# A change to a kernel

A Trainium2 kernel in raw Bass for eight cores. Each change is traced through the code before it is run; then its result is given, and at the end why.

## The inputs

From the reference program:

~~~python
D_MODEL = 2048
BATCH = 1
SEQ = 8192
DEPTH = 2
DEC_BATCH = 16
DEC_SEQ = 16
PAST_LEN = 1024
CHUNK = 64
N_MIXERS = 2
N_ATTN_LAYERS = (DEPTH + 1) // 2
N_CONV_LAYERS = DEPTH // 2
HEAD_DIM = 64
N_HEADS = D_MODEL // HEAD_DIM
N_KV_HEADS = 8
GROUP = N_HEADS // N_KV_HEADS
ATTN_WIDTH = N_HEADS * HEAD_DIM
KV_WIDTH = N_KV_HEADS * HEAD_DIM
WINDOW = 128
WIN_CHUNKS = WINDOW // CHUNK
ROT_DIM = HEAD_DIM // 4
ROPE_THETA = 500000.0
CONV_WIDTH = 31
CONV_CH = D_MODEL
LN_EPS = 1e-5
DEEPNORM_ALPHA = (2.0 * DEPTH) ** 0.25
DEEPNORM_BETA = (8.0 * DEPTH) ** -0.25
def setup_inputs(seed: int = 0) -> dict:
    key = jax.random.key(seed)
    ks = jax.random.split(key, 20)
    f32 = jnp.float32
    wc = min(WINDOW, PAST_LEN)
    nrm = lambda k, shape, s: jax.random.normal(k, shape, f32) * s
    return {
        'x_prompt': nrm(ks[0], (BATCH, SEQ, D_MODEL), 1.0),
        'x_sample': nrm(ks[1], (DEC_BATCH, DEC_SEQ, D_MODEL), 1.0),
        'cache_k': nrm(ks[2], (N_ATTN_LAYERS, DEC_BATCH, wc, N_KV_HEADS, HEAD_DIM), 1.0),
        'cache_v': nrm(ks[3], (N_ATTN_LAYERS, DEC_BATCH, wc, N_KV_HEADS, HEAD_DIM), 1.0),
        'state_conv': nrm(ks[4], (N_CONV_LAYERS, DEC_BATCH, CONV_WIDTH - 1, CONV_CH), 0.5),
        'attn_w_in': nrm(ks[5], (N_ATTN_LAYERS, D_MODEL, 2 * ATTN_WIDTH + 2 * KV_WIDTH), D_MODEL ** -0.5),
        'attn_sink': nrm(ks[6], (N_ATTN_LAYERS, N_HEADS), 0.5),
        'attn_w_out': nrm(ks[7], (N_ATTN_LAYERS, ATTN_WIDTH, D_MODEL), DEEPNORM_BETA * ATTN_WIDTH ** -0.5),
        'conv_w_in': nrm(ks[8], (N_CONV_LAYERS, D_MODEL, 3 * CONV_CH), D_MODEL ** -0.5),
        'conv_w_dw': nrm(ks[9], (N_CONV_LAYERS, CONV_WIDTH, CONV_CH), CONV_WIDTH ** -0.5),
        'conv_b_dw': nrm(ks[10], (N_CONV_LAYERS, CONV_CH), 0.02),
        'conv_ln_g': 1.0 + nrm(ks[11], (N_CONV_LAYERS, CONV_CH), 0.02),
        'conv_ln_b': nrm(ks[12], (N_CONV_LAYERS, CONV_CH), 0.02),
        'conv_w_out': nrm(ks[13], (N_CONV_LAYERS, CONV_CH, D_MODEL), DEEPNORM_BETA * CONV_CH ** -0.5),
        'post_ln_g': 1.0 + nrm(ks[14], (DEPTH, D_MODEL), 0.02),
        'post_ln_b': nrm(ks[15], (DEPTH, D_MODEL), 0.02),
    }
~~~

## The kernel

This version passes the check below. Parts that the changes do not touch are left out, as marked.

~~~python
import numpy as np
import concourse.bass as bass
import concourse.mybir as mybir
from concourse.bass_utils import run_bass_kernel_spmd
from contextlib import ExitStack
F32 = mybir.dt.float32
BF = mybir.dt.bfloat16
AF = mybir.ActivationFunctionType
OP = mybir.AluOpType
NCORES = 8
ALPHA = float((2.0 * 2) ** 0.25)
EPS = 1e-5
NEG = -30000.0
NSLOT = 1280
NU = 288
NC = 280
NE = 7
GATE_BLOCKS = ((128, 512), (640, 512), (1152, 128))
RANGES = ((0, 92), (92, 92), (184, 88))
TILES_C = [(i, i * 128, 128) for i in range(1, 10)]
TILES_E = [(0, 0), (0, 1), (1, 0), (1, 1), None, (2, 0), (2, 1), (3, 0), (3, 1)]
def conv_order(ct):
    if ct == 0:
        return [(p, r) for r in range(3) for p in "abg"]
    if ct == 15:
        return [("a", 0), ("b", 0), ("a", 1), ("b", 1), ("c", 0), ("a", 2), ("c", 1), ("b", 2), ("c", 2), ("c", 3),
                ("g", 0), ("g", 1), ("g", 2)]
    return [("a", 0), ("b", 0), ("g", 0), ("a", 1), ("c", 0), ("b", 1), ("g", 1), ("c", 1), ("a", 2), ("c", 2),
            ("b", 2), ("c", 3), ("g", 2)]
def qk_schedule():
    out, pending, n, f = [], [], 0, 0
    for wb in range(5):
        for i in (range(1, 10) if wb < 4 else range(10)):
            out.append(("group", n, wb, i))
            pending.append((n, wb, i))
            n += 1
            if len(pending) == 5:
                out.append(("flush", f, [(s,) + p for s, p in enumerate(pending[:3])]))
                f += 1
                del pending[:3]
        while pending:
            out.append(("flush", f, [(s,) + p for s, p in enumerate(pending[:3])]))
            f += 1
            del pending[:3]
    return out
# ... lines 46 to 58 left out
def build_nc():
    nc = bass.Bass("TRN2", target_bir_lowering=False)
    pe, act, dve, pool, sp = nc.tensor, nc.scalar, nc.vector, nc.gpsimd, nc.sync
    def din(name, shape):
        return nc.dram_tensor(name, list(shape), F32, kind="ExternalInput").ap()
    def dout(name, shape):
        return nc.dram_tensor(name, list(shape), F32, kind="ExternalOutput").ap()
# ... lines 66 to 95 left out
    x1s = nc.dram_tensor("x1s", [1152, 2048], F32, kind="Internal").ap()
    top = {"at": 16512}
    def sb(name, shape, dt, at=None):
        size = int(np.prod(shape[1:])) * (4 if dt == F32 else 2)
        size = (size + 31) // 32 * 32
        if at is None:
            at = top["at"]
            top["at"] = at + size
        return nc.alloc_sbuf_tensor_at(name, list(shape), dt, offset=at), at + size
# ... lines 105 to 124 left out
    TOP = 229368 // 32 * 32
# ... lines 126 to 165 left out
    rstdc, p = sb("rstdc", [128, 1], F32, p)
# ... lines 167 to 170 left out
    r4, sq = [], []
# ... lines 172 to 194 left out
    Cn, pe0 = sb("Cn", [128, 16, 4, NC], BF, base)
# ... lines 196 to 217 left out
    Wk = [Wk0[:, i, :] for i in range(6)] + [Wk6[:, i, :] for i in range(3)] + [Wk9[:, i, :] for i in range(7)]
    zt = [sb("zt0", [128, 16, 128], F32, p)[0], sb("zt1", [128, 16, 128], F32, pz)[0]]
# ... lines 220 to 222 left out
    lnGe, p = sb("lnGe", [128, 2048], F32, oW)
    mr4 = []
# ... lines 225 to 229 left out
    lnBe, p = sb("lnBe", [128, 2048], F32, pe0)
    x32e = []
# ... lines 232 to 236 left out
    stte, p = sb("stte", [128, 4, 6], F32, p)
    mve, p = sb("mve", [128, 2], F32, p)
    sde, p = sb("sde", [128, 1], F32, p)
    rstde, p = sb("rstde", [128, 1], F32, p)
    assert p <= TOP - 12288
    def ps(es, name, shape, dt):
        return es.enter_context(nc.psum_tensor(name, list(shape), dt))
    with ExitStack() as es:
        psT = [ps(es, "psT%d" % i, [128, 2048], BF) for i in range(2)]
    with ExitStack() as es:
        psA = [ps(es, "psA%d" % i, [128, 512], F32) for i in range(3)]
        psQ = [ps(es, "psQ%d" % i, [128, 512], BF) for i in range(3)]
    with ExitStack() as es:
        pS = [ps(es, "pS%d" % i, [128, 1024], F32) for i in range(2)]
        pO = [ps(es, "pO%d" % i, [128, 512], F32) for i in range(2)]
        pD = [ps(es, "pD%d" % i, [128, 512], F32) for i in range(2)]
    with ExitStack() as es:
        pC = [ps(es, "pC%d" % i, [128, 512], F32) for i in range(6)]
        pT = ps(es, "pT", [128, 2048], BF)
    with ExitStack() as es:
        pa = [ps(es, "pa%d" % i, [128, 512], F32) for i in range(2)]
        pb = [ps(es, "pb%d" % i, [128, 512], F32) for i in range(2)]
        pg = [ps(es, "pg%d" % i, [128, 512], F32) for i in range(2)]
        pc = [ps(es, "pc%d" % i, [128, 512], F32) for i in range(2)]
    with ExitStack() as es:
        pst = [None] * 4
        for s in (2, 3, 0, 1):
            pst[s] = [ps(es, "pst%d_%d" % (s, i), [128, 512], F32) for i in range(2)]
    with ExitStack() as es:
        ps(es, "pst23", [128, 2048], F32)
        pU = ps(es, "pU", [64, 2048], F32)
    with ExitStack() as es:
        pE = [ps(es, "pE%d" % i, [128, 512], F32) for i in range(8)]
    def sem(name):
        return nc.alloc_semaphore(name=name)
    const_ld, lnc_ld, lne_ld, v_ld, st_ld, wp_ld = (
        sem(x) for x in ("const_ld", "lnc_ld", "lne_ld", "vc_ld", "st_ld", "wp_ld"))
    xb_ld = [sem("xb_ld%d" % i) for i in range(2)]
    wa_ld = [sem("wa_ld%d" % i) for i in range(3)]
    wo_ld = [sem("wo_ld%d" % i) for i in range(4)]
    ck_ld = [sem("ck_ld%d" % i) for i in range(2)]
    xc_ld = [sem("xc_ld%d" % i) for i in range(3)]
    xe_ld = [sem("xe_ld%d" % i) for i in range(3)]
    cw_ld = [sem("cw_ld%d" % i) for i in range(2)]
    co_ld = [sem("co_ld%d" % i) for i in range(5)]
# ... lines 282 to 291 left out
    S_pe, P_act, PV_pe, ckT_pe, ckT_dve = (sem(x) for x in ("S_pe", "P_act", "PV_pe", "ckT_pe", "ckT_dve"))
    den_dve, rcp_dve, ln_act, rcp_act, og_dve, att_pool = (
        sem(x) for x in ("den_dve", "rcp_dve", "ln_act", "rcp_act", "og_dve", "att_pool"))
    yc_pe, zc_dve, stc_dve, sdc_act, nc_dve = (sem(x) for x in ("yc_pe", "zc_dve", "stc_dve", "sdc_act", "normc_dve"))
    ye_pe, ze_dve, ste_dve, sde_act, ne_dve = (sem(x) for x in ("ye_pe", "ze_dve", "ste_dve", "sde_act", "norme_dve"))
    x1b_act, x1T_pe, x1T_act = sem("x1b_act"), sem("x1T_pe"), sem("x1T_act")
    stT_pe, stT_dve = sem("stT_pe"), sem("stT_dve")
    a_pe, b_pe, g_pe, sig_act, sg_act, u_dve, fix_pool = (
        sem(x) for x in ("a_pe", "b_pe", "g_pe", "sig_act", "sg_act", "u_dve", "fix_pool"))
    e_pool, conv_pe, c_act, s1_dve, s2_dve = (sem(x) for x in ("e_pool", "conv_pe", "c_act", "s1_dve", "s2_dve"))
    sum_pe, m2_act, var_dve, sdv_act, r_dve, mr_dve = (
        sem(x) for x in ("sum_pe", "m2_act", "var_dve", "sdv_act", "r_dve", "mr_dve"))
    zm_dve, zs_dve, zs_pool, sw_act, h_pool = (sem(x) for x in ("zm_dve", "zs_dve", "zs_pool", "sw_act", "h_pool"))
    ut_pe, ut_act = sem("ut_pe"), sem("ut_act")
    QK = qk_schedule()
    NQ = 46
    FLUSH_OF = {p[1]: e[1] for e in QK if e[0] == "flush" for p in e[2]}
    EVAC_BEFORE = {}
    done = 0
    for e in QK:
        if e[0] == "flush":
            EVAC_BEFORE[e[1]] = done
            done += len(e[2])
    N_EVAC, N_FLUSH = done, len(EVAC_BEFORE)
    GROUPS_THROUGH = [9, 18, 27, 36, 46, 56, 68, 80, 92, 104]
    ITEMS = attn_items()
    NI = len(ITEMS)
    def phases(ap, n):
        return ap[:, 0:4 * n].rearrange("p (s t) -> p s t", s=4)
    def xe_loaded(n):
        return 16 * (n // 3 + 1) + (16 if n % 3 == 1 and n >= 4 else 0)
    def sync_engine():
        for dst, src in ((ident32[:], identd), (cosT[:].rearrange("p a b -> p (a b)"), cosd),
# ... lines 325 to 328 left out
        sp.dma_start(out=nk_p[0:64, :], in_=t32[0][64:128, :]).then_inc(kv_st, 16)
        sp.wait_ge(rot_dve, 46)
        sp.dma_start(out=nk_p[64:128, :], in_=t32[1][0:64, :]).then_inc(kv_st, 16)
# ... lines 332 to 334 left out
        sp.dma_start(out=nv_p[0:64, :], in_=t32[0][64:128, :]).then_inc(kv_st, 16)
        sp.wait_ge(vtail_dve, 2)
        sp.dma_start(out=nv_p[64:128, :], in_=t32[1][0:64, :]).then_inc(kv_st, 16)
# ... lines 338 to 344 left out
        sp.wait_ge(kv_st, 128)
        sp.dma_start(out=lnGc[:], in_=plgd[0]).then_inc(lnc_ld, 16)
        sp.dma_start(out=lnBc[:], in_=plbd[0]).then_inc(lnc_ld, 16)
        def load_xc(n):
            i = TILES_C[n][0]
            sp.dma_start(out=x32c[n % 3][:], in_=xcat[i * 128:(i + 1) * 128, :]).then_inc(xc_ld[n % 3], 16)
        for n in range(3):
            load_xc(n)
        for n in range(9):
            sp.wait_ge(nc_dve, n + 1)
            sp.dma_start(out=x1s[n * 128:(n + 1) * 128, :], in_=x32c[n % 3][:]).then_inc(x1_st[n % 3], 16)
            if n + 3 < 9:
# ... lines 357 to 361 left out
        for ct in range(16):
# ... lines 363 to 369 left out
            for b in range(4):
                sp.wait_ge(c_act, 4 * ct + b + 1)
                for s in range(4):
                    sp.dma_start(out=Cn[32 * b:32 * b + 32, ct, s, :], in_=cst[b][32 * s:32 * s + 32, :]
                                 ).then_inc(c_st[b], 16)
        sp.wait_ge(g_pe, 48)
        sp.dma_start(out=lnGe[:], in_=plgd[1]).then_inc(lne_ld, 16)
        def load_xe(n):
            if TILES_E[n] is None:
                sp.dma_start(out=x32e[n % 3][0:16, :], in_=x1s[1088:1104, :]).then_inc(xe_ld[n % 3], 16)
                sp.dma_start(out=x32e[n % 3][16:32, :], in_=x1s[1120:1136, :]).then_inc(xe_ld[n % 3], 16)
            else:
                s, half = TILES_E[n]
                r0 = 64 + s + 512 * half
                sp.dma_start(out=x32e[n % 3][:], in_=x1s[r0:r0 + 509:4, :]).then_inc(xe_ld[n % 3], 16)
        def store_y(n):
            sp.wait_ge(ne_dve, n + 1)
            if TILES_E[n] is None:
                sp.dma_start(out=y_s[0], in_=x32e[n % 3][0:16, :]).then_inc(y_st[n % 3], 16)
                sp.dma_start(out=y_s[1], in_=x32e[n % 3][16:32, :]).then_inc(y_st[n % 3], 16)
            else:
                s, half = TILES_E[n]
                r0 = s + 512 * half
                sp.dma_start(out=y_p[r0:r0 + 509:4, :], in_=x32e[n % 3][:]).then_inc(y_st[n % 3], 16)
        sp.wait_ge(conv_pe, 64)
        load_xe(0)
        sp.wait_ge(sum_pe, 4)
        load_xe(1)
        sp.dma_start(out=lnBe[:], in_=plbd[1]).then_inc(lne_ld, 16)
        sp.wait_ge(ut_act, 1)
        for s in range(4):
            t0 = 1 if s < 2 else 0
# ... lines 402 to 408 left out
        for n in range(9):
            store_y(n)
            if n + 3 < 9:
                sp.wait_ge(y_st[n % 3], xe_loaded(n))
                load_xe(n + 3)
        sp.wait_ge(kv_st, 128)
        sp.wait_ge(cache_st, 96)
        sp.wait_ge(ut_st, 192)
        for i in range(3):
            sp.wait_ge(y_st[i], xe_loaded(6 + i))
    def pe_project(n, out, lhsT, rhs, done_sem):
        for kk in range(16):
            ins = pe.matmul(out, lhsT=lhsT(kk), rhs=rhs(kk), start=(kk == 0), stop=(kk == 15))
        ins.then_inc(done_sem, 1)
    def tensor_engine():
# ... lines 424 to 436 left out
        def group(g, lhsT, rhs, cols=512):
            if g >= 3:
                pe.wait_ge(proj_act, g - 2)
            for kk in range(16):
                ins = pe.matmul(psA[g % 3][:, 0:cols], lhsT=lhsT(kk), rhs=rhs(kk), start=(kk == 0), stop=(kk == 15))
            ins.then_inc(proj_pe, 1)
# ... lines 443 to 526 left out
        def x1_transposes(n):
            pe.wait_ge(x1b_act, n + 1)
            if n >= 1:
                pe.wait_ge(x1T_act, n)
            for kk in range(16):
                ins = pe.transpose(out=pT[:, kk * 128:(kk + 1) * 128], in_=x1b[:, kk * 128:(kk + 1) * 128],
                                   identity=identb[:])
            ins.then_inc(x1T_pe, 1)
        g = 0
        for n, (i, c0, m) in enumerate(TILES_C):
            for cg in range(4):
                if n == 0:
                    pe.wait_ge(wo_ld[cg], 16)
                if g >= 6:
                    pe.wait_ge(zc_dve, g - 5)
                W = Wc[cg] if cg < 3 else W4c
                for kk in range(16):
                    ins = pe.matmul(pC[g % 6][0:m, :], lhsT=B1[:, kk, c0:c0 + m], rhs=W[:, kk, :],
                                    start=(kk == 0), stop=(kk == 15))
                ins.then_inc(yc_pe, 1)
                g += 1
            if n >= 1:
                x1_transposes(n - 1)
        pp = {"a": (pa, a_pe, u_dve, 0), "b": (pb, b_pe, sig_act, 1), "g": (pg, g_pe, sg_act, 2)}
        def project(ct, part, r):
            it = 3 * ct + r
            p, made, free, col = pp[part]
            t0, n = RANGES[r]
            if it >= 2:
                pe.wait_ge(free, it - 1)
            for kk in range(16):
                ins = pe.matmul(phases(p[it % 2], n), lhsT=cw[ct % 2][:, kk, col * 128:(col + 1) * 128],
                                rhs=x1T[:, kk, :, t0:t0 + n], start=(kk == 0), stop=(kk == 15))
            ins.then_inc(made, 1)
        def depthwise(k):
            ct, b = k // 4, k % 4
            if b == 0:
                pe.wait_ge(up_ld[ct % 3], 256 * (ct // 3 + 1))
            pe.wait_ge(e_pool, k + 1)
            if k >= 2:
                pe.wait_ge(s1_dve, k - 1)
            for j in range(9):
                ins = pe.matmul(pc[k % 2][:, 0:NC], lhsT=E4[k % NE][:, 4 * (8 - j):4 * (8 - j) + 4, :],
                                rhs=Up[ct % 3][:, b, j:j + NC], start=(j == 0), stop=(j == 8))
            ins.then_inc(conv_pe, 1)
        pe.wait_ge(yc_pe, 36)
        pe.wait_ge(zc_dve, 36)
        for ct in range(16):
            pe.wait_ge(cw_ld[ct % 2], 16 * (ct // 2 + 1))
            for part, r in conv_order(ct):
# ... lines 577 to 586 left out
                if part == "c":
                    if ct == 1 and r == 0:
                        pe.wait_ge(stT_dve, 1)
                    depthwise(4 * (ct - 1) + r)
# ... lines 591 to 594 left out
        pe.wait_ge(s2_dve, 65)
        pe.wait_ge(sg_act, 48)
        for s in range(4):
            pe.matmul(pst[s][0][:, 0:NC], lhsT=pmask[:, s, :], rhs=S1[:], start=True, stop=True)
            pe.matmul(pst[s][1][:, 0:NC], lhsT=pmask[:, s, :], rhs=S2[:], start=True, stop=True).then_inc(sum_pe, 1)
        pe.wait_ge(mr_dve, 2)
        for ct in range(16):
            ins = pe.transpose(out=pU[:, ct * 128:(ct + 1) * 128], in_=utail[:, ct, :], identity=ident32[:])
        ins.then_inc(ut_pe, 1)
        pe.wait_ge(mr_dve, 4)
        for n, tile in enumerate(TILES_E):
            m = 32 if tile is None else 128
            if n == 1:
                pe.wait_ge(ut_act, 1)
            for cg in range(4):
                if n >= 2:
                    pe.wait_ge(ze_dve, 4 * (n - 2) + cg + 1)
                for kk in range(16):
                    if n == 0 and cg == 0 and kk in (0, 6, 9, 12, 14):
                        pe.wait_ge(co_ld[(0, 6, 9, 12, 14).index(kk)], 16)
                    if cg == 0 and kk % 4 == 0:
                        pe.wait_ge(h_pool, 4 * n + (kk // 4 + 1 if tile is not None else 4))
                    if tile is None:
                        h = hs[:, kk, :]
                    else:
                        s, half = tile
                        h = G4[:, kk, s, 8 + 128 * half:136 + 128 * half]
                    ins = pe.matmul(pE[4 * (n % 2) + cg][0:m, :], lhsT=h, rhs=Wk[kk][:, cg * 512:(cg + 1) * 512],
                                    start=(kk == 0), stop=(kk == 15))
                ins.then_inc(ye_pe, 1)
    def scalar_engine():
        act.wait_ge(const_ld, 160)
        act.activation(out=esk[:], in_=esk[:], func=AF.Exp).then_inc(esk_act, 1)
        for i in range(0, 10, 2):
            act.wait_ge(xT_pe, i + 1)
            act.activation(out=B1[:, :, i * 128:(i + 1) * 128], in_=psT[0][:].rearrange("p (k n) -> p k n", k=16),
                           func=AF.Copy).then_inc(xT_act, 1)
        for n in range(NQ):
            act.wait_ge(proj_pe, n + 1)
            if n >= 2:
                act.wait_ge(q16_pool, n - 1)
            act.activation(out=t32[n % 2][:], in_=psA[n % 3][:], func=AF.Copy).then_inc(proj_act, 1)
        for i in range(10):
            g = NQ + i
            act.wait_ge(proj_pe, g + 1)
            act.activation(out=V[:, i, :], in_=psA[g % 3][:], func=AF.Copy).then_inc(proj_act, 1)
        g = NQ + 10
        for gt in range(16):
            for c0, n in GATE_BLOCKS:
                act.wait_ge(proj_pe, g + 1)
                act.activation(out=SG[:, gt, c0 - 128:c0 - 128 + n], in_=psA[g % 3][:, 0:n],
                               func=AF.Silu).then_inc(proj_act, 1)
                g += 1
        def numerators(k):
            _, _, _, bcol, jj, nq, _ = ITEMS[k]
            n4 = 4 * nq
            pv = pS[k % 2][:].rearrange("p (h c) -> p h c", h=2)
            act.wait_ge(S_pe, k + 1)
            if k >= 2:
                act.wait_ge(PV_pe, k - 1)
            act.activation(out=P1[k % 2][:, 0:2 * n4].rearrange("p (h c) -> p h c", h=2), in_=pv[:, :, 0:n4],
                           func=AF.Exp, bias=kmA[:, bcol:bcol + 1], scale=0.125)
            act.activation(out=P2[k % 2][:, 0:2 * n4].rearrange("p (h c) -> p h c", h=2), in_=pv[:, :, 256:256 + n4],
                           func=AF.Exp, bias=kmB[:, bcol:bcol + 1], scale=0.125).then_inc(P_act, 1)
        act.wait_ge(q16_pool, NQ)
        act.wait_ge(kv_st, 128)
        numerators(0)
        for k in range(NI):
            if k + 1 < NI:
                numerators(k + 1)
            if k % 2 == 1:
                n4 = 4 * ITEMS[k][5]
                act.wait_ge(den_dve, k + 1)
                act.wait_ge(og_dve, k)
                act.activation(out=rD[:, 0:n4], in_=Dsb[:, 0:n4], func=AF.Ln).then_inc(ln_act, 1)
                act.wait_ge(ln_act, k // 2 + 1)
                act.activation(out=rD[:, 0:n4], in_=rD[:, 0:n4], func=AF.Exp, scale=-1.0).then_inc(rcp_act, 1)
        def x1_cast(n):
            act.wait_ge(nc_dve, n + 1)
            if n >= 1:
                act.wait_ge(x1T_pe, n)
            act.activation(out=x1b[:], in_=x32c[n % 3][:], func=AF.Copy).then_inc(x1b_act, 1)
        def x1_deviation(n):
            act.wait_ge(stc_dve, 4 * n + 2)
            act.activation(out=sdc[:], in_=mvc[:, 1:2], func=AF.Sqrt, bias=epst[:], scale=1.0).then_inc(sdc_act, 1)
        def x1_evac(n):
            pv = pT[:].rearrange("p (k t s) -> p k s t", k=16, s=4)
            act.wait_ge(x1T_pe, n + 1)
            if n == 0:
                act.activation(out=x1T[:, :, :, 0:24], in_=pv[:, :, :, 8:32], func=AF.Copy).then_inc(x1T_act, 1)
            elif n < 8:
                t0 = 24 + 32 * (n - 1)
                act.activation(out=x1T[:, :, :, t0:t0 + 32], in_=pv, func=AF.Copy).then_inc(x1T_act, 1)
            else:
                act.activation(out=x1T[:, :, :, 248:264], in_=pv[:, :, :, 0:16], func=AF.Copy)
                act.activation(out=x1T[:, :, :, 264:268], in_=pv[:, :, :, 16:20], func=AF.Copy)
                act.activation(out=x1T[:, :, :, 268:272], in_=pv[:, :, :, 24:28], func=AF.Copy).then_inc(x1T_act, 1)
        for n in range(8):
            x1_deviation(n)
# ... lines 694 to 696 left out
        def half_tanh(ct, r):
            it = 3 * ct + r
            n = 4 * RANGES[r][1]
            act.wait_ge(b_pe, it + 1)
            if it >= 2:
                act.wait_ge(u_dve, it - 1)
            act.activation(out=sig[it % 2][:, 0:n], in_=pb[it % 2][:, 0:n], func=AF.Tanh, scale=0.5).then_inc(sig_act, 1)
        def gate(ct, r):
            it = 3 * ct + r
            t0, n = RANGES[r]
            act.wait_ge(g_pe, it + 1)
            act.activation(out=G4[:, ct, :, t0:t0 + n], in_=phases(pg[it % 2], n), func=AF.Silu).then_inc(sg_act, 1)
        def depthwise_out(k):
            act.wait_ge(conv_pe, k + 1)
            if k >= 4:
                act.wait_ge(c_st[k % 4], 64 * (k // 4))
            act.activation(out=cst[k % 4][:], in_=pc[k % 2][:, 0:NC], func=AF.Identity, bias=bpoly[:, k:k + 1], scale=1.0)
            if k >= 2:
                act.wait_ge(s2_dve, k)
            act.activation(out=sq[k % 2][:], in_=pc[k % 2][:, 0:NC], func=AF.Square, bias=bpoly[:, k:k + 1],
                           scale=1.0).then_inc(c_act, 1)
        for ct in range(16):
            for part, r in conv_order(ct):
                if part == "b":
                    half_tanh(ct, r)
                elif part == "g":
                    gate(ct, r)
                    if ct == 0 and r == 0:
                        x1_cast(8)
                    if ct == 0 and r == 1:
                        x1_evac(8)
                elif part == "c":
                    depthwise_out(4 * (ct - 1) + r)
        for b in range(4):
            depthwise_out(60 + b)
        def squared_mean(s):
            act.wait_ge(sum_pe, s + 1)
            act.activation(out=m2[s][:], in_=pst[s][0][:, 0:NC], func=AF.Square, scale=1.0 / 2048).then_inc(m2_act, 1)
        def swish(n):
            for q in range(4):
                if TILES_E[n] is None:
                    if q == 0:
                        act.wait_ge(zs_dve, 8)
                elif n == 0:
                    act.wait_ge(zs_dve, q + 1)
                else:
                    act.wait_ge(zs_pool, 4 * (n - 1 - (n > 4)) + q + 1)
                w = 64 if TILES_E[n] is None else 128
                for ct in range(4 * q, 4 * q + 4):
                    ins = act.activation(out=zt[n % 2][:, ct, 0:w], in_=zt[n % 2][:, ct, 0:w], func=AF.Silu,
                                         bias=clb[:, ct:ct + 1], scale=clg[:, ct:ct + 1])
                ins.then_inc(sw_act, 1)
        def deviation(s):
            act.wait_ge(var_dve, s + 1)
            act.activation(out=m2[s][:], in_=r4[s][:], func=AF.Sqrt, bias=epst[:], scale=1.0).then_inc(sdv_act, 1)
        def y_deviation(n):
            m = 32 if TILES_E[n] is None else 128
            act.wait_ge(ste_dve, 4 * n + 2)
            act.activation(out=sde[0:m, :], in_=mve[0:m, 1:2], func=AF.Sqrt, bias=epst[0:m, :],
                           scale=1.0).then_inc(sde_act, 1)
        squared_mean(0)
        for s in range(1, 4):
            squared_mean(s)
            deviation(s - 1)
        deviation(3)
        swish(0)
        act.wait_ge(ut_pe, 1)
        act.activation(out=ut_sb[:], in_=pU[:], func=AF.Copy, scale=0.5).then_inc(ut_act, 1)
        swish(1)
        for n in range(9):
            y_deviation(n)
            if n + 2 < 9:
                swish(n + 2)
    def vector_tail(n, m, banks, zb, lnG, lnB, stt, mv, sd, rstd, made, xld, xld_at, ln_ld, z_dve, st_dve,
                    sd_act, norm_dve):
        for cg in range(4):
            dve.wait_ge(made, 4 * n + cg + 1)
            if cg == 0:
                dve.wait_ge(xld, xld_at)
                if n >= 1:
                    dve.wait_ge(norm_dve, n)
            cs = slice(cg * 512, (cg + 1) * 512)
            dve.scalar_tensor_tensor(out=zb[0:m, cs], in0=zb[0:m, cs], scalar=ALPHA, in1=banks[cg][0:m, :],
                                     op0=OP.mult, op1=OP.add).then_inc(z_dve, 1)
            dve.wait_ge(z_dve, 4 * n + cg + 1)
            ins = dve.bn_stats(out=stt[0:m, cg, :], in_=zb[0:m, cs])
        ins.then_inc(st_dve, 1)
        dve.wait_ge(st_dve, 4 * n + 1)
        dve.bn_aggr(out=mv[0:m, :], in_=stt[0:m, :, :].rearrange("p a b -> p (a b)")).then_inc(st_dve, 1)
        dve.wait_ge(st_dve, 4 * n + 2)
        if n == 0:
            dve.wait_ge(ln_ld, 32)
        dve.scalar_tensor_tensor(out=zb[0:m, :], in0=zb[0:m, :], scalar=mv[0:m, 0:1], in1=lnG[0:m, :],
                                 op0=OP.subtract, op1=OP.mult).then_inc(st_dve, 1)
        dve.wait_ge(sd_act, n + 1)
        dve.reciprocal(out=rstd[0:m, :], in_=sd[0:m, :]).then_inc(st_dve, 1)
        dve.wait_ge(st_dve, 4 * n + 4)
        dve.scalar_tensor_tensor(out=zb[0:m, :], in0=zb[0:m, :], scalar=rstd[0:m, 0:1], in1=lnB[0:m, :],
                                 op0=OP.mult, op1=OP.add).then_inc(norm_dve, 1)
    def vector_engine():
        dve.wait_ge(const_ld, 160)
        dve.tensor_copy(out=identb[:], in_=ident32[:])
        for s in range(4):
            dve.memset(pmask[:, s, :], 0.0)
            dve.tensor_scalar(out=cmask[32 * s:32 * s + 32, :], in0=ident32[32 * s:32 * s + 32, 32 * s:32 * s + 32],
                              scalar1=0.5, scalar2=None, op0=OP.mult)
        dve.memset(epst[:], EPS)
        dve.memset(onesb[:], 1.0).then_inc(const_dve, 1)
        dve.wait_ge(const_dve, 1)
# ... lines 806 to 813 left out
        for ev in QK:
            if ev[0] == "group":
                _, n, wb, i = ev
                xv = t32[n % 2][:].rearrange("p (h d) -> p h d", d=64)
                x1, x2 = xv[:, :, 0:8], xv[:, :, 8:16]
                cb = cosT[:, i, :].unsqueeze(1).broadcast_to([128, 8, 8])
                sn = sinT[:, i, :].unsqueeze(1).broadcast_to([128, 8, 8])
                dve.wait_ge(proj_act, n + 1)
# ... lines 822 to 828 left out
                dve.tensor_tensor(out=x1, in0=rv[0], in1=rv[1], op=OP.subtract)
                dve.tensor_tensor(out=x2, in0=rv[2], in1=rv[3], op=OP.add).then_inc(rot_dve, 1)
            else:
                _, f, batch = ev
# ... lines 833 to 843 left out
        for k in range(NI):
            _, _, _, _, jj, nq, qc0 = ITEMS[k]
            n4 = 4 * nq
            if k == 40:
                for b in range(2):
                    dve.wait_ge(ckT_pe, b + 1)
                    dve.tensor_copy(out=KTc[:, :, b, :],
                                    in_=pS[1][:, 0:256].bitcast(BF).rearrange("p (c n) -> p c n", c=4)).then_inc(ckT_dve, 1)
            esb = esk[:, jj * 4:(jj + 1) * 4].unsqueeze(2).broadcast_to([128, 4, nq])
            dve.wait_ge(PV_pe, k + 1)
            if k == 0:
                dve.wait_ge(esk_act, 1)
            dve.tensor_tensor(out=Dsb[:, 0:n4].rearrange("p (g q) -> p g q", g=4),
                              in0=pD[k % 2][:, 0:n4].rearrange("p (g q) -> p g q", g=4), in1=esb,
                              op=OP.add).then_inc(den_dve, 1)
            if k % 2 == 0:
                dve.wait_ge(den_dve, k + 1)
                dve.reciprocal(out=rD[:, 0:n4], in_=Dsb[:, 0:n4]).then_inc(rcp_dve, 1)
                dve.wait_ge(rcp_dve, k // 2 + 1)
            else:
                dve.wait_ge(rcp_act, k // 2 + 1)
            if k >= 1:
                dve.wait_ge(att_pool, k)
            dve.tensor_tensor(out=og[:, 0:n4], in0=pO[k % 2][:, 0:n4], in1=rD[:, 0:n4], op=OP.mult).then_inc(og_dve, 1)
        for n, (i, c0, m) in enumerate(TILES_C):
            vector_tail(n, m, [pC[(4 * n + cg) % 6] for cg in range(4)], x32c[n % 3], lnGc, lnBc, sttc, mvc, sdc,
                        rstdc, yc_pe, xc_ld[n % 3], 16 * (n // 3 + 1), lnc_ld, zc_dve, stc_dve, sdc_act, nc_dve)
        def gated(ct, r):
            it = 3 * ct + r
            t0, n = RANGES[r]
            a, s = phases(pa[it % 2], n), phases(sig[it % 2], n)
            U = Ust[ct % 2]
            dve.wait_ge(a_pe, it + 1)
            dve.wait_ge(sig_act, it + 1)
            if r == 0 and ct >= 2:
                dve.wait_ge(up_ld[(ct - 2) % 3], 256 * ((ct - 2) // 3 + 1))
            if r < 2:
                ins = dve.scalar_tensor_tensor(out=U[:, :, t0:t0 + n], in0=s, scalar=1.0, in1=a, op0=OP.add, op1=OP.mult)
            else:
                for c0, d0, w in ((0, 184, 80), (80, 272, 4), (84, 284, 4)):
                    dve.scalar_tensor_tensor(out=U[:, :, d0:d0 + w], in0=s[:, :, c0:c0 + w], scalar=1.0,
                                             in1=a[:, :, c0:c0 + w], op0=OP.add, op1=OP.mult)
                ins = dve.scalar_tensor_tensor(out=utail[:, ct, :].rearrange("p (s t) -> p s t", s=4),
                                               in0=s[:, :, 72:88], scalar=1.0, in1=a[:, :, 72:88],
                                               op0=OP.add, op1=OP.mult)
            ins.then_inc(u_dve, 1)
        def sums(k):
            dve.wait_ge(c_act, k + 1)
            if k >= 1:
                dve.wait_ge(s2_dve, k + 1)
            dve.scalar_tensor_tensor(out=S1[:], in0=pc[k % 2][:, 0:NC], scalar=bpoly[:, k:k + 1], in1=S1[:],
                                     op0=OP.add, op1=OP.add).then_inc(s1_dve, 1)
            dve.tensor_tensor(out=S2[:], in0=S2[:], in1=sq[k % 2][:], op=OP.add).then_inc(s2_dve, 1)
        for ct in range(16):
            for part, r in conv_order(ct):
                if part == "b":
                    if ct == 0 and r == 2:
                        dve.wait_ge(stT_pe, 1)
                        dve.tensor_scalar(out=stT[:].rearrange("p c n -> p (c n)"), in0=pT[:, 0:1024], scalar1=2.0,
                                          scalar2=None, op0=OP.mult).then_inc(stT_dve, 1)
                        dve.memset(S1[:], 0.0)
                        dve.memset(S2[:], 0.0).then_inc(s2_dve, 1)
# ... lines 906 to 912 left out
        def variance(s):
            dve.wait_ge(m2_act, s + 1)
            dve.scalar_tensor_tensor(out=r4[s][:], in0=pst[s][1][:, 0:NC], scalar=1.0 / 2048, in1=m2[s][:],
                                     op0=OP.mult, op1=OP.subtract).then_inc(var_dve, 1)
        def statistics(s):
            dve.wait_ge(sdv_act, s + 1)
            dve.reciprocal(out=r4[s][:], in_=m2[s][:]).then_inc(r_dve, 1)
            dve.wait_ge(r_dve, s + 1)
            dve.scalar_tensor_tensor(out=mr4[s][:], in0=pst[s][0][:, 0:NC], scalar=1.0 / 2048, in1=r4[s][:],
                                     op0=OP.mult, op1=OP.mult).then_inc(mr_dve, 1)
        def scaled(n):
            z = zt[n % 2]
            if n >= 2:
                dve.wait_ge(h_pool, 4 * (n - 1))
            if TILES_E[n] is None:
                for s in range(4):
                    dve.tensor_tensor(out=z[:, :, 16 * s:16 * s + 16], in0=Cn[:, :, s, 264:280],
                                      in1=r4[s][:, 264:280].unsqueeze(1).broadcast_to([128, 16, 16]),
                                      op=OP.mult).then_inc(zm_dve, 1)
                dve.wait_ge(zm_dve, 4 * (n + 1))
                for s in range(4):
                    dve.tensor_tensor(out=z[:, :, 16 * s:16 * s + 16], in0=z[:, :, 16 * s:16 * s + 16],
                                      in1=mr4[s][:, 264:280].unsqueeze(1).broadcast_to([128, 16, 16]),
                                      op=OP.subtract).then_inc(zs_dve, 1)
                return
            s, half = TILES_E[n]
            fs = slice(128 * half, 128 * half + 128)
            for q in range(4):
                cs = slice(4 * q, 4 * q + 4)
                if n == 0:
                    for b in range(4):
                        dve.wait_ge(c_st[b], 64 * (4 * q + 4))
                dve.tensor_tensor(out=z[:, cs, :], in0=Cn[:, cs, s, fs],
                                  in1=r4[s][:, fs].unsqueeze(1).broadcast_to([128, 4, 128]),
                                  op=OP.mult).then_inc(zm_dve, 1)
                if n == 0:
                    dve.wait_ge(zm_dve, q + 1)
                    dve.tensor_tensor(out=z[:, cs, :], in0=z[:, cs, :],
                                      in1=mr4[s][:, fs].unsqueeze(1).broadcast_to([128, 4, 128]),
                                      op=OP.subtract).then_inc(zs_dve, 1)
        dve.wait_ge(s2_dve, 65)
        variance(0)
        variance(1)
        statistics(0)
        dve.wait_ge(mr_dve, 1)
        scaled(0)
        variance(2)
        variance(3)
        for s in range(1, 4):
            statistics(s)
        dve.wait_ge(mr_dve, 4)
        scaled(1)
        for n, tile in enumerate(TILES_E):
            if n + 2 < 9:
                scaled(n + 2)
            vector_tail(n, 32 if tile is None else 128, pE[4 * (n % 2):4 * (n % 2) + 4], x32e[n % 3], lnGe, lnBe, stte,
                        mve, sde, rstde, ye_pe, xe_ld[n % 3], xe_loaded(n), lne_ld, ze_dve, ste_dve, sde_act, ne_dve)
    def load_wa(wb):
        pool.dma_start(out=Wc[wb % 3][:], in_=wina[:, wb * 512:(wb + 1) * 512].rearrange("(k p) n -> p k n", p=128)
                       ).then_inc(wa_ld[wb % 3], 16)
    def load_cw(ct):
        pool.dma_start(out=cw[ct % 2][:], in_=cwin[:, ct * 384:(ct + 1) * 384].rearrange("(k p) n -> p k n", p=128)
                       ).then_inc(cw_ld[ct % 2], 16)
    def load_cout(k, dst, k0, k1):
        pool.dma_start(out=dst, in_=cwout[k0 * 128:k1 * 128, :].rearrange("(k p) n -> p k n", p=128)
                       ).then_inc(co_ld[k], 16)
    def gpsimd_engine():
        for wb in range(3):
            load_wa(wb)
# ... lines 982 to 1017 left out
        pool.dma_start(out=st16[:], in_=stpd).then_inc(st_ld, 16)
        pool.wait_ge(yc_pe, 36)
        load_cw(1)
        pool.dma_start(out=wpoly[:].rearrange("p a b -> p (a b)"), in_=wpolyd).then_inc(wp_ld, 16)
        def bands(ct):
            for k in range(4 * ct, 4 * ct + 4):
                if k >= NE:
                    pool.wait_ge(conv_pe, k - NE + 1)
                pool.tensor_tensor(out=E4[k % NE][:], in0=cmask[:].unsqueeze(1).broadcast_to([128, 36, 32]),
                                   in1=wpoly[:, k, :].unsqueeze(2).broadcast_to([128, 36, 32]),
                                   op=OP.mult).then_inc(e_pool, 1)
# ... lines 1029 to 1035 left out
        for ct in range(16):
            U = Ust[ct % 2]
# ... lines 1038 to 1046 left out
                pool.wait_ge(g_pe, 3 * ct + 3)
                if ct + 2 < 16:
                    load_cw(ct + 2)
                else:
                    load_cout(1, Wk6[:], 6, 9)
                if ct == 2:
                    load_cout(0, Wk0[:], 0, 6)
                bands(ct + 1)
        pool.wait_ge(g_pe, 48)
        load_cout(2, Wk9[:, 0:3, :], 9, 12)
        load_cout(3, Wk9[:, 3:5, :], 12, 14)
        load_cout(4, Wk9[:, 5:7, :], 14, 16)
        def centred(n):
            s, half = TILES_E[n]
            for q in range(4):
                cs = slice(4 * q, 4 * q + 4)
                pool.wait_ge(zm_dve, 4 * n + q + 1)
                pool.tensor_tensor(out=zt[n % 2][:, cs, :], in0=zt[n % 2][:, cs, :],
                                   in1=mr4[s][:, 128 * half:128 * half + 128].unsqueeze(1).broadcast_to([128, 4, 128]),
                                   op=OP.subtract).then_inc(zs_pool, 1)
        def gate_out(n):
            z = zt[n % 2]
            for q in range(4):
                if TILES_E[n] is None:
                    pool.wait_ge(sw_act, 4 * n + 4)
                    h = G4[:, :, q, 264:272].rearrange("p c (b t) -> p c b t", b=2)
                    out = hs[:].rearrange("p c (b t s) -> p c b t s", b=2, s=4)[:, :, :, :, q]
                    zq = z[:, :, 16 * q:16 * q + 16].rearrange("p c (b t) -> p c b t", t=4)[:, :, 0:4:3, :]
                else:
                    s, half = TILES_E[n]
                    pool.wait_ge(sw_act, 4 * n + q + 1)
                    out = h = G4[:, 4 * q:4 * q + 4, s, 8 + 128 * half:136 + 128 * half]
                    zq = z[:, 4 * q:4 * q + 4, :]
                pool.tensor_tensor(out=out, in0=zq, in1=h, op=OP.mult).then_inc(h_pool, 1)
        gate_out(0)
        for n in range(1, 9):
            if TILES_E[n] is not None:
                centred(n)
            gate_out(n)
    sync_engine()
    tensor_engine()
    scalar_engine()
    vector_engine()
    gpsimd_engine()
    return nc
def _perm_q():
    perm = np.zeros(2048, dtype=np.int64)
    for j in range(4):
        for g in range(4):
            for half in range(2):
                for d in range(64):
                    perm[(j * 4 + g) * 128 + half * 64 + d] = ((2 * j + half) * 4 + g) * 64 + d
    return perm
_NC_CACHE = {}
def kernel(x_prompt, x_sample, cache_k, cache_v, state_conv, attn_w_in, attn_sink, attn_w_out,
# ... lines 1102 to 1130 left out
    bpoly = np.ascontiguousarray(np.tile(np.asarray(conv_b_dw, f)[0].reshape(64, 32).T, (4, 1)))
# ... lines 1132 to 1136 left out
    half = 8
# ... lines 1138 to 1191 left out
    R = res.results
# ... lines 1193 to 1203 left out
~~~

## The check

Each version is built for the chip and then run in the instruction-level simulator with its race detector on. The run must end, and the outputs must be finite and agree with the reference within bounds. A version can fail by a data race, a semaphore race, a deadlock, NaN or inf, wrong values, a read of memory that it has not written, or a refusal by the build. The simulator fills memory that was never written with NaN and refuses most reads of bytes that still belong to an earlier tile.

## Change 1, to the kernel above

~~~diff
--- before.py
+++ after.py
@@ -266,7 +266,8 @@
         ps(es, "pst23", [128, 2048], F32)
         pU = ps(es, "pU", [64, 2048], F32)
     with ExitStack() as es:
-        pE = [ps(es, "pE%d" % i, [128, 512], F32) for i in range(8)]
+        pE = [ps(es, "pE%d" % i, [128, 512], F32) for i in range(4)]
+        pR = [ps(es, "pR%d" % i, [128, 512], F32) for i in range(4)]
     def sem(name):
         return nc.alloc_semaphore(name=name)
     const_ld, lnc_ld, lne_ld, v_ld, st_ld, wp_ld = (
@@ -301,7 +302,8 @@
     e_pool, conv_pe, c_act, s1_dve, s2_dve = (sem(x) for x in ("e_pool", "conv_pe", "c_act", "s1_dve", "s2_dve"))
     sum_pe, m2_act, var_dve, sdv_act, r_dve, mr_dve = (
         sem(x) for x in ("sum_pe", "m2_act", "var_dve", "sdv_act", "r_dve", "mr_dve"))
-    zm_dve, zs_dve, zs_pool, sw_act, h_pool = (sem(x) for x in ("zm_dve", "zs_dve", "zs_pool", "sw_act", "h_pool"))
+    zm_dve, zs_dve, sw_act, h_pool = (sem(x) for x in ("zm_dve", "zs_dve", "sw_act", "h_pool"))
+    rp_act, sce_act, ne_pool = sem("rp_act"), sem("sce_act"), sem("norme_pool")
     ut_pe, ut_act = sem("ut_pe"), sem("ut_act")
     QK = qk_schedule()
     NQ = 46
@@ -383,7 +385,10 @@
                 r0 = 64 + s + 512 * half
                 sp.dma_start(out=x32e[n % 3][:], in_=x1s[r0:r0 + 509:4, :]).then_inc(xe_ld[n % 3], 16)
         def store_y(n):
-            sp.wait_ge(ne_dve, n + 1)
+            if n < 8:
+                sp.wait_ge(ne_pool, n + 1)
+            else:
+                sp.wait_ge(ne_dve, 1)
             if TILES_E[n] is None:
                 sp.dma_start(out=y_s[0], in_=x32e[n % 3][0:16, :]).then_inc(y_st[n % 3], 16)
                 sp.dma_start(out=y_s[1], in_=x32e[n % 3][16:32, :]).then_inc(y_st[n % 3], 16)
@@ -604,11 +609,9 @@
         pe.wait_ge(mr_dve, 4)
         for n, tile in enumerate(TILES_E):
             m = 32 if tile is None else 128
-            if n == 1:
-                pe.wait_ge(ut_act, 1)
             for cg in range(4):
-                if n >= 2:
-                    pe.wait_ge(ze_dve, 4 * (n - 2) + cg + 1)
+                if n >= 1:
+                    pe.wait_ge(ze_dve, 4 * (n - 1) + cg + 1)
                 for kk in range(16):
                     if n == 0 and cg == 0 and kk in (0, 6, 9, 12, 14):
                         pe.wait_ge(co_ld[(0, 6, 9, 12, 14).index(kk)], 16)
@@ -619,7 +622,7 @@
                     else:
                         s, half = tile
                         h = G4[:, kk, s, 8 + 128 * half:136 + 128 * half]
-                    ins = pe.matmul(pE[4 * (n % 2) + cg][0:m, :], lhsT=h, rhs=Wk[kk][:, cg * 512:(cg + 1) * 512],
+                    ins = pe.matmul(pE[cg][0:m, :], lhsT=h, rhs=Wk[kk][:, cg * 512:(cg + 1) * 512],
                                     start=(kk == 0), stop=(kk == 15))
                 ins.then_inc(ye_pe, 1)
     def scalar_engine():
@@ -734,13 +737,7 @@
             act.activation(out=m2[s][:], in_=pst[s][0][:, 0:NC], func=AF.Square, scale=1.0 / 2048).then_inc(m2_act, 1)
         def swish(n):
             for q in range(4):
-                if TILES_E[n] is None:
-                    if q == 0:
-                        act.wait_ge(zs_dve, 8)
-                elif n == 0:
-                    act.wait_ge(zs_dve, q + 1)
-                else:
-                    act.wait_ge(zs_pool, 4 * (n - 1 - (n > 4)) + q + 1)
+                act.wait_ge(zs_dve, 4 * n + (4 if TILES_E[n] is None else q + 1))
                 w = 64 if TILES_E[n] is None else 128
                 for ct in range(4 * q, 4 * q + 4):
                     ins = act.activation(out=zt[n % 2][:, ct, 0:w], in_=zt[n % 2][:, ct, 0:w], func=AF.Silu,
@@ -762,19 +759,28 @@
         swish(0)
         act.wait_ge(ut_pe, 1)
         act.activation(out=ut_sb[:], in_=pU[:], func=AF.Copy, scale=0.5).then_inc(ut_act, 1)
+        for s in range(4):
+            act.wait_ge(mr_dve, s + 1)
+            act.activation(out=pR[s][:, 0:256], in_=r4[s][:, 0:256], func=AF.Copy)
+            act.activation(out=pR[s][:, 256:512], in_=mr4[s][:, 0:256], func=AF.Copy).then_inc(rp_act, 1)
         swish(1)
         for n in range(9):
             y_deviation(n)
             if n + 2 < 9:
                 swish(n + 2)
+            if n < 8:
+                m = 32 if TILES_E[n] is None else 128
+                act.wait_ge(ste_dve, 4 * n + 4)
+                act.activation(out=x32e[n % 3][0:m, :], in_=x32e[n % 3][0:m, :], func=AF.Copy,
+                               scale=rstde[0:m, 0:1]).then_inc(sce_act, 1)
     def vector_tail(n, m, banks, zb, lnG, lnB, stt, mv, sd, rstd, made, xld, xld_at, ln_ld, z_dve, st_dve,
-                    sd_act, norm_dve):
+                    sd_act, norm_dve, used):
         for cg in range(4):
             dve.wait_ge(made, 4 * n + cg + 1)
             if cg == 0:
                 dve.wait_ge(xld, xld_at)
                 if n >= 1:
-                    dve.wait_ge(norm_dve, n)
+                    dve.wait_ge(st_dve, 4 * n)
             cs = slice(cg * 512, (cg + 1) * 512)
             dve.scalar_tensor_tensor(out=zb[0:m, cs], in0=zb[0:m, cs], scalar=ALPHA, in1=banks[cg][0:m, :],
                                      op0=OP.mult, op1=OP.add).then_inc(z_dve, 1)
@@ -789,7 +795,11 @@
         dve.scalar_tensor_tensor(out=zb[0:m, :], in0=zb[0:m, :], scalar=mv[0:m, 0:1], in1=lnG[0:m, :],
                                  op0=OP.subtract, op1=OP.mult).then_inc(st_dve, 1)
         dve.wait_ge(sd_act, n + 1)
+        if used is not None and n >= 1:
+            dve.wait_ge(used, n)
         dve.reciprocal(out=rstd[0:m, :], in_=sd[0:m, :]).then_inc(st_dve, 1)
+        if used is not None and n < 8:
+            return
         dve.wait_ge(st_dve, 4 * n + 4)
         dve.scalar_tensor_tensor(out=zb[0:m, :], in0=zb[0:m, :], scalar=rstd[0:m, 0:1], in1=lnB[0:m, :],
                                  op0=OP.mult, op1=OP.add).then_inc(norm_dve, 1)
@@ -867,7 +877,7 @@
             dve.tensor_tensor(out=og[:, 0:n4], in0=pO[k % 2][:, 0:n4], in1=rD[:, 0:n4], op=OP.mult).then_inc(og_dve, 1)
         for n, (i, c0, m) in enumerate(TILES_C):
             vector_tail(n, m, [pC[(4 * n + cg) % 6] for cg in range(4)], x32c[n % 3], lnGc, lnBc, sttc, mvc, sdc,
-                        rstdc, yc_pe, xc_ld[n % 3], 16 * (n // 3 + 1), lnc_ld, zc_dve, stc_dve, sdc_act, nc_dve)
+                        rstdc, yc_pe, xc_ld[n % 3], 16 * (n // 3 + 1), lnc_ld, zc_dve, stc_dve, sdc_act, nc_dve, None)
         def gated(ct, r):
             it = 3 * ct + r
             t0, n = RANGES[r]
@@ -942,14 +952,16 @@
                 if n == 0:
                     for b in range(4):
                         dve.wait_ge(c_st[b], 64 * (4 * q + 4))
-                dve.tensor_tensor(out=z[:, cs, :], in0=Cn[:, cs, s, fs],
-                                  in1=r4[s][:, fs].unsqueeze(1).broadcast_to([128, 4, 128]),
+                if n == 0:
+                    r, mr = r4[s][:, fs], mr4[s][:, fs]
+                else:
+                    r, mr = pR[s][:, fs], pR[s][:, 256 + 128 * half:384 + 128 * half]
+                    dve.wait_ge(rp_act, s + 1)
+                dve.tensor_tensor(out=z[:, cs, :], in0=Cn[:, cs, s, fs], in1=r.unsqueeze(1).broadcast_to([128, 4, 128]),
                                   op=OP.mult).then_inc(zm_dve, 1)
-                if n == 0:
-                    dve.wait_ge(zm_dve, q + 1)
-                    dve.tensor_tensor(out=z[:, cs, :], in0=z[:, cs, :],
-                                      in1=mr4[s][:, fs].unsqueeze(1).broadcast_to([128, 4, 128]),
-                                      op=OP.subtract).then_inc(zs_dve, 1)
+                dve.wait_ge(zm_dve, 4 * n + q + 1)
+                dve.tensor_tensor(out=z[:, cs, :], in0=z[:, cs, :], in1=mr.unsqueeze(1).broadcast_to([128, 4, 128]),
+                                  op=OP.subtract).then_inc(zs_dve, 1)
         dve.wait_ge(s2_dve, 65)
         variance(0)
         variance(1)
@@ -965,8 +977,8 @@
         for n, tile in enumerate(TILES_E):
             if n + 2 < 9:
                 scaled(n + 2)
-            vector_tail(n, 32 if tile is None else 128, pE[4 * (n % 2):4 * (n % 2) + 4], x32e[n % 3], lnGe, lnBe, stte,
-                        mve, sde, rstde, ye_pe, xe_ld[n % 3], xe_loaded(n), lne_ld, ze_dve, ste_dve, sde_act, ne_dve)
+            vector_tail(n, 32 if tile is None else 128, pE, x32e[n % 3], lnGe, lnBe, stte,
+                        mve, sde, rstde, ye_pe, xe_ld[n % 3], xe_loaded(n), lne_ld, ze_dve, ste_dve, sde_act, ne_dve, sce_act)
     def load_wa(wb):
         pool.dma_start(out=Wc[wb % 3][:], in_=wina[:, wb * 512:(wb + 1) * 512].rearrange("(k p) n -> p k n", p=128)
                        ).then_inc(wa_ld[wb % 3], 16)
@@ -1056,14 +1068,6 @@
         load_cout(2, Wk9[:, 0:3, :], 9, 12)
         load_cout(3, Wk9[:, 3:5, :], 12, 14)
         load_cout(4, Wk9[:, 5:7, :], 14, 16)
-        def centred(n):
-            s, half = TILES_E[n]
-            for q in range(4):
-                cs = slice(4 * q, 4 * q + 4)
-                pool.wait_ge(zm_dve, 4 * n + q + 1)
-                pool.tensor_tensor(out=zt[n % 2][:, cs, :], in0=zt[n % 2][:, cs, :],
-                                   in1=mr4[s][:, 128 * half:128 * half + 128].unsqueeze(1).broadcast_to([128, 4, 128]),
-                                   op=OP.subtract).then_inc(zs_pool, 1)
         def gate_out(n):
             z = zt[n % 2]
             for q in range(4):
@@ -1079,10 +1083,14 @@
                     zq = z[:, 4 * q:4 * q + 4, :]
                 pool.tensor_tensor(out=out, in0=zq, in1=h, op=OP.mult).then_inc(h_pool, 1)
         gate_out(0)
-        for n in range(1, 9):
-            if TILES_E[n] is not None:
-                centred(n)
-            gate_out(n)
+        gate_out(1)
+        for n in range(8):
+            if n + 2 < 9:
+                gate_out(n + 2)
+            m = 32 if TILES_E[n] is None else 128
+            pool.wait_ge(sce_act, n + 1)
+            pool.tensor_tensor(out=x32e[n % 3][0:m, :], in0=x32e[n % 3][0:m, :], in1=lnBe[0:m, :],
+                               op=OP.add).then_inc(ne_pool, 1)
     sync_engine()
     tensor_engine()
     scalar_engine()
~~~

### Trace

1. The hunks, in order.
- PSUM: `pE` shrinks to four banks and `pR` takes four.
- Semaphores: `zs_pool` goes; `rp_act`, `sce_act` and `ne_pool` arrive.
- `store_y`: waits `ne_pool` for n<8 and `ne_dve` 1 for n=8.
- PE: the `ut_act` wait goes; `ze_dve` is waited one tile back; the bank is `pE[cg]`.
- `swish`: one `zs_dve` formula.
- ACT: copies `r4`/`mr4` into `pR`, and scales `x32e` by `rstde`.
- `vector_tail`: `norm_dve` n becomes `st_dve` 4n, `used` is added, and there is an early return.
- `scaled`: reads `pR` and subtracts on DVE.
- Pool: `centred` goes; the `lnBe` add arrives; `gate_out` is reordered.

2. PSUM map. A [128,512] F32 tensor is 2 KiB, one bank. `pst` is allocated in order 2, 3, 0, 1, so pst2 and pst3 hold banks 0-3, pst0 holds 4-5 and pst1 holds 6-7. `pst23` fills banks 0-3 and `pU` fills 4-7. Now `pE` is 0-3 and `pR[s]` is bank 4+s. The total is still eight banks.

3. Does `pR` overwrite live data? pst0 and pst1 are last read in `statistics(0)` and `statistics(1)`; PE has `pe.wait_ge(mr_dve, 2)` before it writes `pU`. ACT then has `act.wait_ge(ut_pe, 1)`, the `ut_sb` copy that reads `pU`, and only then the `pR` writes. Reader of `pU` and writer of `pR` are both ACT, and the Trainium skill (PSUM page) states that ScalarE's queue is strict FIFO. Nothing else touches banks 4-7: PE now stays in 0-3. That also answers the removed `ut_act` wait in PE, since it protected only the old `pE[4..7]`. Closed.

4. Is `pR` filled before use, and free of bank conflicts? ACT runs `act.wait_ge(mr_dve, s + 1)`, writes columns 0:256 from `r4[s]` and 256:512 from `mr4[s]`, and the second carries `rp_act`. DVE for n>=1, the None tile n=4 apart, has `dve.wait_ge(rp_act, s + 1)` before the multiply. n=1 is (0,1): it needs `rp_act` 1, and reads columns 128:256 and 384:512 of bank 4. n=5 is (2,0): it needs 3, and reads 0:128 and 256:384 of bank 6. n=8 is (3,1): it needs 4. ACT may be writing bank 5 while DVE reads bank 4, which are different banks. After `rp_act` 4 ACT never touches these banks. All 512 columns are written.

5. Operand legality in `scaled`. The multiply takes `Cn` from SBUF and `r` from PSUM; the subtract takes `z` from SBUF and `mr` from PSUM. The Trainium skill's PSUM page allows one PSUM tensor input per VectorE instruction, and each has exactly one. The tail's `scalar_tensor_tensor` likewise has one. The ACT writes to PSUM are F32, a 4-byte dtype. Pool's new operands `x32e` and `lnBe` are both SBUF. The new scaling uses a [m,1] F32 `scale`; `swish` already passes a column of `clg` as scale, and the engine takes such a pointer operand.

6. `zs_dve` counts. Every tile now adds four, the None tile included through its four s steps. `swish(0)` needs 1..4, `swish(1)` 5..8, `swish(4)` 20 for every q, `swish(5)` 21..24, `swish(8)` 33..36; the total is 36. `zm_dve` before the subtract is 4n+q+1: 5 for n=1,q=0; n=4 waits 20; n=5 starts at 21. One engine increments each. The `zt` reuse waits `h_pool` 4(n-1), which is the end of `gate_out(n-2)`. Counts agree.

7. PE over four banks. Tile 0 starts after `mr_dve` 4, so pst2 and pst3 have been read. Tile 1, cg=0 waits `ze_dve` 1; tile 4, cg=2 waits 15; tile 8, cg=3 waits 32. Each is the DVE read of that bank for the previous tile. DVE reads tile n only at `ye_pe` 4n+cg+1. PE writing bank cg while DVE reads bank cg+1 is a pair of different banks.

8. Does the weaker `st_dve` wait hurt tile C? Four increments per tile: last `bn_stats`, `bn_aggr`, subtract, reciprocal. `st_dve` 4n says reciprocal n-1 ended, so `stt`, `mv` and `sd` of n-1 have been read. The final normalisation of n-1 may still read `rstdc`; can reciprocal n overwrite it? Before that come waits such as `z_dve` 4n+1, from instructions later than the normalisation in a FIFO engine, so it has finished. `zb` is a different one of three buffers, and `nc_dve` still counts one per tile for `store` and `x1_cast`.

9. The E tail split. For n<8 DVE returns after the reciprocal. ACT waits `ste_dve` 4n+4, so the subtract on `x32e` and `rstde` are complete, and scales in place. Pool waits `sce_act` n+1 and adds `lnBe`; store waits `ne_pool` n+1. Is `rstde` overwritten while ACT reads it? DVE waits `sce_act` n before reciprocal n. For n=8 that is 8, from ACT's n=7. Then `st_dve` 36, the full normalisation, and `ne_dve` 1, which is the only increment E makes. `store_y(8)` waits exactly 1.

10. Does Pool see `lnBe` loaded? Pool has no `lne_ld` wait, but DVE waits `lne_ld` 32 (both loads) at n=0 before the subtract, whose successor raises `ste_dve` 4, which ACT waits on before `sce_act` 1, which Pool waits on. The chain closes it. The reload of `x32e[n % 3]` comes after the store's `y_st`, so after ACT and Pool; tail n+3 waits `xe_ld`.

11. Could the loop lock up? At start: ACT finishes `deviation(3)`, `swish(0)`, the `pU` copy (PE needs only `mr_dve` 2), then `mr_dve` 4, which DVE raises before `scaled(1)`; then `rp_act` frees DVE. Middle, n=3: DVE `scaled(5)` needs `h_pool` 16, `gate_out(3)`, which Pool does before add(1) but after add(0), needing `sce_act` 1. `sw_act` for `gate_out(3)` comes from ACT's iteration 1 `swish(3)`, needing `scaled(3)`, already done in DVE's iteration 1. DVE tail(3) needs `sce_act` 3: ACT's scale(2) follows `swish(4)`, whose `zs_dve` 20 DVE raised at its iteration 2, and `ste_dve` 12 from tail(2). `sd_act` 4 comes from ACT's next `y_deviation(3)`. Last: n=7 and n=8 make no further `scaled` or `swish`; Pool does `gate_out(8)` at its n=6 after `swish(8)`, and PE tile 8 then runs. No cycle appears.

12. Values. Copies to `pR` are F32. `(x-mean)*G*rstd+B` is the same formula in separate steps. n=4 uses 32 rows in the scale, the add and the store alike. Parts of gpsimd_engine and sync_engine are left out, but the printed E-phase lines decide this.

13. Weighing: no fault stands. The riskiest new access is the ACT write of `pR` over `pU` and its DVE read, closed by ACT's FIFO after `ut_pe` and by `dve.wait_ge(rp_act, s + 1)`; next is `rstde`, closed by `used`. The forecast is a pass.

Verdict before the run: it passes the check (chance of passing: 88 in 100).

### Result

The version failed with a data race.

~~~text
RaceCondition: Single-core race (core 0)
WRITE(pR0) without proper synchronization with prior op READ(pU) which is Activation instruction #616, but this WRITE is only synchronized with Activation instructions through #597.
Prior Instruction I-10281 : ACT Activation out=[dt.float32@ut_sb_153_set:[[2048, 64], [1, 2048]]] in=[dt.float32@pU_set:[[2048, 64], [1, 2048]], 0, 0.5, 0] func=ActivationFunctionType.Copy  update:S[ut_act]++1
Current Instruction I-10283 : ACT Activation out=[dt.float32@pR0_set:[[512, 128], [1, 256]]] in=[dt.float32@r4_0_102_set:[[280, 128], [1, 256]], 0, 1, 0] func=ActivationFunctionType.Copy 
~~~

## Trying a fix

The prior operation, Activation #616 (I-10281), is the copy of `pU` into `ut_sb`, which raises `ut_act`. The current one, I-10283, is ACT's first write of `pR[0]`, with ACT ordered only behind its own instructions through #597. `pU` covers banks 4-7 and `pR[0]` is bank 4, so both touch the same bytes. Between them stands only `act.wait_ge(mr_dve, s + 1)`, a DVE count that says nothing of #616. Step 3 of the trace mapped this overlap but took queue order for completion; `ut_pe` orders the transposes, not ACT's read. The change's loop over `pR` set it off. The repair has to supply completion of the copy before the first `pR` write: a wait on `ut_act` ahead of the loop, which covers all four banks. A PE wait would not hold ACT. The `rstdc` reuse of step 8 is covered by its wait on the later `z_dve`.

~~~diff
--- before.py
+++ after.py
@@ -760,4 +760,5 @@
         act.wait_ge(ut_pe, 1)
         act.activation(out=ut_sb[:], in_=pU[:], func=AF.Copy, scale=0.5).then_inc(ut_act, 1)
+        act.wait_ge(ut_act, 1)
         for s in range(4):
             act.wait_ge(mr_dve, s + 1)
~~~

The copy raises `ut_act` when it completes, so every `pR` write then follows the read of `pU`. The wait stands after the copy in ACT's own program and the copy depends only on `ut_pe`, so it cannot lock up; the count stays 1 and no space is added. A second fault could still lie in the tail split or in the DVE reads of `pR`, which this run did not reach, but their counts and waits recount cleanly. Chance of passing: 88 in 100.

The patched version passed the check.

The run confirms that the wait on `ut_act` cures the reported fault within the detector's rule; the patched version was not run on a chip. The change is kept whole. What is given up is any overlap of the `pU` copy with the first `pR` write. The wait could equally stand between `act.wait_ge(mr_dve, s + 1)` and that write. The tail split and the DVE reads of `pR` also passed as they stand.

## Why change 1 failed

The rule comes from the message: the detector does not accept program order between two compute instructions of one engine such as ACT as ordering a read before a later write; it needs a wait that covers the reader's completion, or an explicit drain. Before the change, PE overwrote those banks as `pE[4..7]`, behind its own `pe.wait_ge(ut_act, 1)`.

Whether a chip is harmed is not settled: the Trainium skill measures stale data for a same-engine read after a write, and this is a write after a read.

The trace in hindsight. Step 3 went wrong: "Reader of `pU` and writer of `pR` are both ACT, and the Trainium skill (PSUM page) states that ScalarE's queue is strict FIFO." It did not ask which semaphore ACT waits on after the copy. What it says of the removed PE wait is true, since PE no longer writes the old `pE[4..7]`, but `pR` takes over those same banks and its writer was given no wait in exchange.

The printed code shows that an engine waits on its own semaphores, though these two waits guard a read after a write: ACT follows its `Ln` activation with `act.wait_ge(ln_act, k // 2 + 1)`, and DVE follows its own `zm_dve` increment with a `zm_dve` wait. The `pU` copy increments `ut_act`, but in the failing version no such wait followed it.

Step 13 repeated the error by naming FIFO as part of what closes the access. Step 8 also argued from a FIFO engine, but there a wait on the later `z_dve` count supplies the completion, and the patched version passed with it. Step 2's bank map is right and gave the overlap. The counts in steps 6, 7 and 11 hold.

To carry over. When a change moves the reuse of a buffer from another engine to the engine that last read it, check that a wait before the new write still covers the reader's completion. It may be on the count that the reader raises, or on one raised by a later compute instruction of the same engine, as with `z_dve` in step 8.
